# A change to a kernel

A Trainium2 kernel in Tile for eight cores. Each change is traced through the code before it is run; then its result is given, and at the end why.

## The inputs

From the reference program:

~~~python
D_MODEL = 1024
BATCH = 1
SEQ = 256
DEPTH = 1
POOL_WIDTH = D_MODEL // 2
POOL_WINDOWS = (2, 4, 8, 16)
N_POOL_GROUPS = 4
POOL_GROUP = POOL_WIDTH // N_POOL_GROUPS
HEAD_DIM = 64
N_Q_HEADS = (D_MODEL // 2) // HEAD_DIM
N_KV_HEADS = N_Q_HEADS // 4
Q_PER_KV = N_Q_HEADS // N_KV_HEADS
ATTN_WIDTH = N_Q_HEADS * HEAD_DIM
KV_WIDTH = N_KV_HEADS * HEAD_DIM
WINDOW = 128
BLOCK = 128
N_BUCKETS = 32
MAX_DISTANCE = 128
N_EXPERTS = 32
TOP_K = 4
D_FF = D_MODEL
SWIGLU_LIMIT = 7.0
SWIGLU_ALPHA = 1.702
RMS_EPS = 1e-5
IN_WIDTH = POOL_WIDTH + ATTN_WIDTH + 2 * KV_WIDTH + 2 * D_MODEL
SPLITS = (POOL_WIDTH,
          POOL_WIDTH + ATTN_WIDTH,
          POOL_WIDTH + ATTN_WIDTH + KV_WIDTH,
          POOL_WIDTH + ATTN_WIDTH + 2 * KV_WIDTH,
          POOL_WIDTH + ATTN_WIDTH + 2 * KV_WIDTH + D_MODEL)
kernel_name = "hybrid_pool_swa_sink_moe"
_drawn_inputs = setup_float32
def setup_float32(seed: int = 0) -> dict:
    key = jax.random.key(0)
    ks = jax.random.split(key, 20)
    f32 = jnp.float32
    n = lambda k, shape, s: jax.random.normal(k, shape, f32) * s
    return {
        "x": n(ks[0], (BATCH, SEQ, D_MODEL), 1.0),
        "norm1_g": 1.0 + n(ks[1], (DEPTH, D_MODEL), 0.02),
        "w_in": n(ks[2], (DEPTH, D_MODEL, IN_WIDTH), D_MODEL ** -0.5),
        "pool_w": n(ks[3], (DEPTH, N_POOL_GROUPS, POOL_GROUP, POOL_GROUP), POOL_GROUP ** -0.5),
        "pool_scale": 1.0 + n(ks[4], (DEPTH, POOL_WIDTH), 0.02),
        "w_pool_proj": n(ks[5], (DEPTH, POOL_WIDTH, D_MODEL), POOL_WIDTH ** -0.5),
        "sinks": n(ks[6], (DEPTH, N_Q_HEADS), 1.0),
        "w_attn_proj": n(ks[7], (DEPTH, ATTN_WIDTH, D_MODEL), ATTN_WIDTH ** -0.5),
        "w_out": n(ks[8], (DEPTH, D_MODEL, D_MODEL), D_MODEL ** -0.5),
        "norm2_g": 1.0 + n(ks[9], (DEPTH, D_MODEL), 0.02),
        "w_router": n(ks[10], (DEPTH, D_MODEL, N_EXPERTS), D_MODEL ** -0.5),
        "b_router": n(ks[11], (DEPTH, N_EXPERTS), 0.01),
        "w_up": n(ks[12], (DEPTH, N_EXPERTS, D_MODEL, 2 * D_FF), D_MODEL ** -0.5),
        "b_up": n(ks[13], (DEPTH, N_EXPERTS, 2 * D_FF), 0.01),
        "w_down": n(ks[14], (DEPTH, N_EXPERTS, D_FF, D_MODEL), D_FF ** -0.5),
        "b_down": n(ks[15], (DEPTH, N_EXPERTS, D_MODEL), 0.01),
        "rel_bias": n(ks[16], (N_BUCKETS, N_Q_HEADS), 0.5),
        "final_g": 1.0 + n(ks[17], (D_MODEL,), 0.02),
    }
def setup_float32(seed=0):
    import zlib
    import numpy as np
    out = dict(_drawn_inputs(seed))
    spreads = {}
    factors = {'sinks': 2.829, 'b_up': 8.0, 'b_down': 8.0, 'final_g': 2.871}
    for name, (base, spread) in spreads.items():
        noise = np.random.default_rng([zlib.crc32(name.encode()), seed]).standard_normal(out[name].shape)
        drawn = base * np.exp(spread * noise) if base else spread * noise
        out[name] = __import__('jax').numpy.asarray(drawn.astype(out[name].dtype))
    for name, factor in factors.items():
        out[name] = (out[name] * factor).astype(out[name].dtype)
    return out
def setup_inputs():
    return {k: jnp.asarray(v).astype(jnp.bfloat16) for k, v in setup_float32(0).items()}
~~~

## The kernel

This version passes the check below.

~~~python
import math
import numpy as np
import ml_dtypes
from concourse import mybir, bass
G8 = [list(range(8))]
C = ("core_a", "core_b", "hbm")
AF = mybir.ActivationFunctionType
OP = mybir.AluOpType
BF = mybir.dt.bfloat16
F32 = mybir.dt.float32
AX = mybir.AxisListType
def input_shard_spec():
    return {
        "w_up": (None, C, None, None),
        "w_down": (None, C, None, None),
        "b_up": (None, C, None),
        "b_down": (None, C, None),
        "w_attn_proj": (None, None, C),
        "w_pool_proj": (None, None, C),
        "w_out": (None, C, None),
    }
def t5_bucket(dist):
    d = np.maximum(dist, 1).astype(np.float32)
    large = 16 + (np.log(d / 16) / math.log(128 / 16) * 16).astype(np.int32)
    large = np.minimum(large, 31)
    return np.where(dist < 16, dist, large).astype(np.int32)
def constants():
    onehot = np.zeros((33, 384), np.float32)
    for i in range(384):
        if 128 <= i <= 255:
            onehot[t5_bucket(np.array([255 - i]))[0], i] = 1.0
        else:
            onehot[32, i] = 1.0
    band = np.zeros((4, 256, 256), np.float32)
    for g, w in enumerate((2, 4, 8, 16)):
        for s in range(256):
            lo = max(0, s - w + 1)
            band[g, lo : s + 1, s] = 1.0 / min(s + 1, w)
            band[g, s, s] -= 1.0
    b = ml_dtypes.bfloat16
    band = np.concatenate([band[:, 0:128, 0:144], band[:, 128:256, 128:256]], 2)
    return onehot.astype(b), band.astype(b)
def kernel(tc, ins, outs):
    nc = tc.nc
    onehot_np, band_np = constants()
    c_onehot = nc.inline_tensor(onehot_np, name="c_onehot")
    c_band = nc.inline_tensor(band_np, name="c_band")
    skew = nc.dram_tensor("skew_row", [1, 384], BF)
    x = ins["x"][0]
    w_in = ins["w_in"][0]
    out = outs[0][0]
    sb = tc.alloc_tile_pool(name="sb", bufs=1)
    wpool = tc.alloc_tile_pool(name="wp", bufs=8)
    wk = tc.alloc_tile_pool(name="wk", bufs=2)
    ps = tc.alloc_tile_pool(name="ps", bufs=4, space=bass.MemoryType.PSUM)
    tags = ["bk", "acc"]
    def bank(shape, dt=F32):
        t = tags[0]
        tags.append(tags.pop(0))
        return ps.tile(shape, dt, name="bk", tag=t)
    share = {"xs": "b0", "part0": "b0", "wpart": "b0", "xn": "b1", "R1": "b1", "full0": "b1", "hT": "b7", "bu": "b7", "wap": "b8", "bd": "b8", "G1": "b2", "R20": "b2", "wA": "b4", "Y": "b4", "wG": "b5", "t2": "b5", "fin": "b5", "th": "b6", "S": "b6", "wo": "b9", "R21": "b9", "part1": "b10", "M": "b10", "m1": "c1", "m2": "c2", "qk": "c3", "h2": "c3", "pwT": "c4", "P": "c4", "pw": "c5", "h2T": "c5", "wpp": "c6", "wrf": "c6", "BB": "c7", "PG": "c9", "gain2": "c11", "full1": "c1", "part2": "c3", "R22": "c8", "oh": "c8"}
    def st(shape, dt, name):
        return sb.tile(shape, dt, name=name, tag=share.get(name, name))
    warm = st([128, 1], F32, "warm")
    nc.gpsimd.memset(warm[:], 0.0)
    nc.scalar.activation(warm[:], warm[:], AF.Exp)
    SEG = [(0, 0, 128), (512, 2, 64), (768, 3, 64)]
    xs = st([128, 2, 1024], BF, "xs")
    for b in range(2):
        nc.scalar.dma_start(out=xs[:, b, :], in_=x[b * 128 : (b + 1) * 128, :])
    wu_d = ins["w_up"][0]
    wd_d = ins["w_down"][0]
    first = wpool.tile([128, 4, 2048], BF, name="w", tag="w")
    nc.sync.dma_start(out=first[:, 0, 0:1024], in_=wu_d[0][0:128, 0:1024])
    pid = nc.sync.partition_id()
    ones = st([128, 128], BF, "ones")
    nc.gpsimd.memset(ones[:], 1.0)
    def mask(name, pattern, op, base, mul):
        t = st([128, 128], BF, name)
        nc.gpsimd.affine_select(t[:], ones[:], pattern, op, 0.0, base=base, channel_multiplier=mul)
        return t[:]
    mhalf = st([128, 1], F32, "mhalf")
    nc.gpsimd.memset(mhalf[:], -0.5)
    ident = mask("ident", [[-1, 128]], OP.is_equal, 0, 1)
    oh = st([33, 384], BF, "oh")
    nc.scalar.dma_start(out=oh[:], in_=c_onehot[:, :])
    rbw = st([33, 1], BF, "rbw")
    nc.gpsimd.memset(rbw[32:33, :], -1e30)
    nc.sync.dma_start(out=rbw[0:32, :], in_=ins["rel_bias"][:, bass.ds(pid, 1)])
    wA = st([128, 8, 256], BF, "wA")
    wG = st([128, 8, 256], BF, "wG")
    wv = w_in.rearrange("(j p) f -> p j f", p=128)
    nc.sync.dma_start(out=wA[:, :, 0:64], in_=wv[:, :, bass.ds(pid * 64 + 512, 64)])
    nc.sync.dma_start(out=wA[:, :, 64:128], in_=wv[:, :, bass.ds((pid // 4) * 64 + 1024, 64)])
    nc.sync.dma_start(out=wA[:, :, 128:192], in_=wv[:, :, bass.ds((pid // 4) * 64 + 1152, 64)])
    nc.sync.dma_start(out=wA[:, :, 192:256], in_=wv[:, :, bass.ds(pid * 64, 64)])
    rows = st([12, 128], BF, "rows")
    nc.scalar.dma_start(out=rows[0:8, :], in_=ins["norm1_g"][0].rearrange("(j p) -> j p", p=128))
    nc.scalar.dma_start(out=rows[8:12, :], in_=ins["pool_scale"][0].rearrange("(g d) -> g d", d=128))
    BB = st([128, 386], BF, "BB")
    nc.sync.dma_start(out=first[:, 0, 1024:2048], in_=wu_d[0][0:128, 1024:2048])
    sk1 = st([128, 1], BF, "sk1")
    nc.sync.dma_start(out=sk1[:], in_=ins["sinks"][0, bass.ds(pid, 1)].partition_broadcast(128))
    band = st([128, 272], BF, "band")
    pw = st([128, 4, 128], BF, "pw")
    wpp = st([128, 4, 128], BF, "wpp")
    wap = st([64, 8, 128], BF, "wap")
    wo = st([128, 1024], BF, "wo")
    xo = st([128, 256], BF, "xo")
    xo_view = x.rearrange("(a s q) f -> s a q f", a=2, s=8)
    grow = st([4, 256], BF, "grow")
    frow = st([4, 256], BF, "frow")
    wr = st([128, 8, 32], BF, "wr")
    br = st([32, 32], BF, "br")
    wu, wd = [], []
    stream = []
    def piece(out_, in_):
        d = nc.sync.dma_start(out=out_, in_=in_)
        depth = 3 if len(stream) < 12 else 4
        if len(stream) >= depth:
            tc.add_manual_dep(d.ins, stream[-depth].ins.name, mybir.DependencyInfo(mybir.DependencyClass.Sync, mybir.DependencyReason.DATA), reason="throttle")
        stream.append(d)
    def extra(n):
        if n == 1:
            nc.sync.dma_start(out=wG[:, :, 0:128], in_=wv[:, :, bass.ds(pid * 128 + 1280, 128)])
            nc.sync.dma_start(out=band[:], in_=c_band[bass.ds(pid // 2, 1)].rearrange("o p s -> p (o s)"))
        if n == 2:
            nc.sync.dma_start(out=wG[:, :, 128:256], in_=wv[:, :, bass.ds(pid * 128 + 2304, 128)])
        if n == 3:
            nc.sync.dma_start(out=pw[:], in_=ins["pool_w"][0].rearrange("g (p k) d -> (g p) k d", k=4))
        if n == 4:
            nc.sync.dma_start(out=wpp[:], in_=ins["w_pool_proj"][0].rearrange("(g d) f -> d g f", d=128))
        if n == 5:
            nc.sync.dma_start(out=wap[:], in_=ins["w_attn_proj"][0].rearrange("(c r) f -> r c f", r=64))
        if n == 6:
            nc.sync.dma_start(out=wo[:], in_=ins["w_out"][0])
        if n == 6:
            nc.sync.dma_start(out=wr[:], in_=ins["w_router"][0].rearrange("(j p) e -> p j e", p=128))
        for c in {5: (0,), 6: (1,), 7: (2,), 8: (3,)}.get(n, ()):
            nc.sync.dma_start(out=xo[c * 32 : c * 32 + 32, :], in_=xo_view[bass.ds(pid, 1), :, :, c * 256 : c * 256 + 256].rearrange("s a q f -> (s a) q f"))
    def load_up(e, after=lambda n: None):
        halves = []
        for h in range(2):
            t = first if e == 0 and h == 0 else wpool.tile([128, 4, 2048], BF, name="w", tag="w")
            for k in range(4):
                for q in range(2):
                    if e == 0 and h == 0 and k == 0:
                        continue
                    qs = slice(q * 1024, (q + 1) * 1024)
                    piece(t[:, k, qs], wu_d[e].rearrange("(j p) f -> p j f", p=128)[:, 4 * h + k, qs])
                after(4 * h + k + 1)
            halves.append(t)
        wu.append(halves)
    def load_down(e):
        t = wpool.tile([128, 8, 1024], BF, name="w", tag="w")
        wdv = wd_d[e].rearrange("(j p) f -> p j f", p=128)
        for k in range(4):
            if e == 3 and k == 3:
                for js in (slice(0, 4), slice(4, 7), slice(7, 8)):
                    piece(t[:, js, 768:1024], wdv[:, js, 768:1024])
            elif e < 3:
                for q in range(2):
                    piece(t[:, 2 * k + q, :], wdv[:, 2 * k + q, :])
            else:
                piece(t[:, :, k * 256 : (k + 1) * 256], wdv[:, :, k * 256 : (k + 1) * 256])
        wd.append(t)
    load_up(0, extra)
    flipm = mask("flipm", [[1, 128]], OP.is_equal, -127, 1)
    bp = bank([1, 384])
    nc.tensor.matmul(bp[:], rbw[:], oh[:], start=True, stop=True)
    vrow = st([1, 384], BF, "vrow")
    nc.vector.tensor_copy(vrow[:], bp[:])
    nc.scalar.dma_start(out=skew[:, :], in_=vrow[:])
    sk = skew[0, :]
    nc.scalar.dma_start(out=BB[:, 129:385], in_=bass.AP(sk.tensor, sk.offset, [[1, 128], [1, 256]]))
    nc.gpsimd.tensor_copy(BB[:, 128:129], sk1[:])
    nc.gpsimd.tensor_copy(BB[:, 385:386], sk1[:])
    nc.gpsimd.tensor_copy(BB[:, 0:128], BB[:, 257:385])
    ssq = st([128, 2], F32, "ssq")
    xn = st([128, 2, 1024], BF, "xn")
    rs1 = st([128, 2], F32, "rs1")
    hT = st([128, 8, 256], BF, "hT")
    cols = st([128, 12], BF, "cols")
    tp = bank([128, 12], BF)
    nc.tensor.transpose(tp[:], rows[:], ident[0:12, 0:12])
    nc.vector.tensor_copy(cols[:], tp[:])
    g1, psc = cols[:, 0:8], cols[:, 8:12]
    for b in range(2):
        nc.scalar.activation(xn[:, b, :], xs[:, b, :], AF.Square, accum_out=ssq[:, b : b + 1])
        nc.vector.tensor_scalar(rs1[:, b : b + 1], ssq[:, b : b + 1], 1.0 / 1024, 1e-5, OP.mult, OP.add)
        nc.gpsimd.tensor_tensor(rs1[:, b : b + 1], rs1[:, b : b + 1], mhalf[:], OP.pow)
        nc.vector.tensor_scalar(xn[:, b, :], xs[:, b, :], rs1[:, b : b + 1], None, OP.mult)
        tp = bank([128, 8, 128], BF)
        for j in range(8):
            nc.tensor.transpose(tp[:, j, :], xn[:, b, j * 128 : (j + 1) * 128], ident)
        nc.vector.tensor_tensor(hT[:, :, b * 128 : (b + 1) * 128], tp[:], g1.unsqueeze(2).to_broadcast([128, 8, 128]), OP.mult)
    qk = st([64, 2, 256], BF, "qk")
    qp = bank([64, 2, 256])
    for i in range(2):
        for j in range(8):
            nc.tensor.matmul(qp[:, i, :], wA[:, j, i * 64 : i * 64 + 64], hT[:, j, :], start=(j == 0), stop=(j == 7))
    nc.vector.tensor_scalar(qk[:, 0, :], qp[:, 0, :], 0.125, None, OP.mult)
    nc.scalar.copy(qk[:, 1, :], qp[:, 1, :])
    vu = st([128, 2, 128], BF, "vu")
    vp = bank([128, 2, 128])
    for b in range(2):
        for j in range(8):
            nc.tensor.matmul(vp[:, b, :], hT[:, j, b * 128 : (b + 1) * 128], wA[:, j, 128:256], start=(j == 0), stop=(j == 7))
    nc.scalar.copy(vu[:], vp[:])
    nc.gpsimd.dma_start(out=grow[:], in_=ins["norm2_g"][0].rearrange("(c f) -> c f", c=4))
    for lo, c0, f in SEG:
        nc.gpsimd.dma_start(out=frow[:, lo // 4 : lo // 4 + f], in_=ins["final_g"][c0 * 256 : c0 * 256 + 4 * f].rearrange("(c f) -> c f", c=4))
    nc.gpsimd.dma_start(out=br[:], in_=ins["b_router"][0].partition_broadcast(32))
    strict = mask("strict", [[1, 128]], OP.is_gt, 0, -1)
    incl = mask("incl", [[1, 128]], OP.is_ge, 0, -1)
    iota1t = st([128, 2, 64], BF, "iota1")
    nc.gpsimd.iota(iota1t[:], [[0, 2], [1, 64]], base=1, channel_multiplier=0, allow_small_or_imprecise_dtypes=True)
    iota1 = iota1t[:].rearrange("p a b -> p (a b)")
    identf = st([128, 128], F32, "identf")
    nc.gpsimd.tensor_copy(identf[:], ident)
    quad = st([128, 4, 32], F32, "quad")
    nc.gpsimd.tensor_add(quad[:, 0, :], identf[:, 0:32], identf[:, 32:64])
    nc.gpsimd.tensor_add(quad[:, 1, :], identf[:, 64:96], identf[:, 96:128])
    nc.gpsimd.tensor_add(quad[:, 0, :], quad[:, 0, :], quad[:, 1, :])
    for c in range(1, 4):
        nc.gpsimd.tensor_copy(quad[:, c, :], quad[:, 0, :])
    sel = st([4, 4, 128], BF, "sel")
    nc.gpsimd.tensor_copy(sel[:], ident[0:4, 0:4].unsqueeze(2).to_broadcast([4, 4, 128]))
    sel2 = st([4, 4, 128], BF, "sel2")
    nc.gpsimd.tensor_scalar(sel2[:], sel[:], 2.0, None, OP.mult)
    blk = st([4, 4, 32], BF, "blk")
    nc.gpsimd.tensor_copy(blk[:], sel[:, :, 0:32])
    sp = bank([128, 386])
    nc.tensor.matmul(sp[:], flipm, BB[:], start=True, stop=False, skip_group_check=True)
    nc.tensor.matmul(sp[:, 0:128], qk[:, 0, 0:128], qk[:, 1, 0:128], start=False, stop=True, skip_group_check=True)
    nc.tensor.matmul(sp[:, 129:385], qk[:, 0, 128:256], qk[:, 1, :], start=False, stop=True, skip_group_check=True)
    nmx = st([128, 2], F32, "nmx")
    nc.vector.tensor_reduce(nmx[:, 0:1], sp[:, 0:129], AX.X, OP.max, negate=True)
    nc.vector.tensor_reduce(nmx[:, 1:2], sp[:, 129:386], AX.X, OP.max, negate=True)
    pe = st([128, 386], BF, "pe")
    den = st([128, 2], F32, "den")
    nc.scalar.activation(pe[:, 0:129], sp[:, 0:129], AF.Exp, bias=nmx[:, 0:1], accum_out=den[:, 0:1])
    nc.scalar.activation(pe[:, 129:386], sp[:, 129:386], AF.Exp, bias=nmx[:, 1:2], accum_out=den[:, 1:2])
    rden = st([128, 2], F32, "rden")
    nc.vector.reciprocal(rden[:], den[:])
    pn = st([128, 3, 128], BF, "pn")
    nc.vector.tensor_scalar(pn[:, 0, :], pe[:, 0:128], rden[:, 0:1], None, OP.mult)
    nc.vector.tensor_scalar(pn[:, 1:3, :].rearrange("p a b -> p (a b)"), pe[:, 129:385], rden[:, 1:2], None, OP.mult)
    tp = bank([128, 3, 128], BF)
    for i in range(3):
        nc.tensor.transpose(tp[:, i, :], pn[:, i, :], ident)
    pT = st([128, 3, 128], BF, "pT")
    nc.vector.tensor_copy(pT[:], tp[:])
    az = bank([128, 256])
    nc.tensor.matmul(az[64:128, 0:128], vu[:, 0, 64:128], band[:, 0:128], start=True, stop=True, skip_group_check=True)
    nc.tensor.matmul(az[64:128, 128:256], vu[:, 1, 64:128], band[:, 144:272], start=True, stop=False, skip_group_check=True)
    nc.tensor.matmul(az[64:128, 128:144], vu[:, 0, 64:128], band[:, 128:144], start=False, stop=True, skip_group_check=True)
    nc.tensor.matmul(az[0:64, 0:128], vu[:, 0, 0:64], pT[:, 0, :], start=True, stop=True, skip_group_check=True)
    nc.tensor.matmul(az[0:64, 128:256], vu[:, 0, 0:64], pT[:, 1, :], start=True, stop=False, skip_group_check=True)
    nc.tensor.matmul(az[0:64, 128:256], vu[:, 1, 0:64], pT[:, 2, :], start=False, stop=True, skip_group_check=True)
    azs = st([128, 256], BF, "azs")
    nc.vector.tensor_copy(azs[:], az[:])
    G1 = st([128, 8, 256], BF, "G1")
    def exchange(stream, dst, src, **kw):
        with tc.collective(replica_groups=G8, shared_outs=[dst], sems=1, stream=stream) as cc:
            (r,) = cc.sems
            inc = cc.remote_dma_broadcast_einops(dst, src, remote_sem=r, **kw)
            cc.wait_inc(r, inc, acquire=[dst])
    exchange("s0", G1[:], azs[:], repeat="R p f -> S p R f")
    th = st([128, 2, 256], F32, "th")
    gp = bank([128, 2, 256])
    for i in range(2):
        for j in range(8):
            nc.tensor.matmul(gp[:, i, :], wG[:, j, i * 128 : i * 128 + 128], hT[:, j, :], start=(j == 0), stop=(j == 7))
    nc.scalar.activation(th[:], gp[:], AF.Tanh, scale=0.5)
    tp = bank([128, 4, 128], BF)
    for k in range(4):
        nc.tensor.transpose(tp[:, k, :], pw[:, k, :], ident)
    pwT = st([128, 128, 4], BF, "pwT")
    for k in range(4):
        nc.vector.tensor_tensor(pwT[:, :, k].rearrange("d (g p) -> d g p", g=4), tp[:, k, :].rearrange("d (g p) -> d g p", g=4), psc.unsqueeze(2).to_broadcast([128, 4, 32]), OP.mult)
    M = st([128, 8, 128], BF, "M")
    for h in range(2):
        mp = bank([128, 4, 128])
        for k in range(4):
            c = 4 * h + k
            nc.tensor.matmul(mp[64:128, k, :], pwT[:, c * 16 : c * 16 + 16, :].rearrange("d p k -> d (p k)"), wpp[:, c // 2, :], start=True, stop=True)
        nc.scalar.copy(M[64:128, 4 * h : 4 * h + 4, :], mp[64:128])
    ya = bank([128, 256])
    yp = bank([128, 256])
    for c in range(8):
        nc.tensor.matmul(ya[:], wap[:, c, :], G1[0:64, c, :], start=(c == 0), stop=(c == 7))
        nc.tensor.matmul(yp[:], M[64:128, c, :], G1[64:128, c, :], start=(c == 0), stop=(c == 7))
    m1 = st([128, 256], F32, "m1")
    m2 = st([128, 256], F32, "m2")
    mx = st([128, 256], BF, "mx")
    nc.vector.scalar_tensor_tensor(m1[:], th[:, 0, :], 1.0, yp[:], OP.add, OP.mult)
    nc.vector.scalar_tensor_tensor(m2[:], th[:, 1, :], 1.0, ya[:], OP.add, OP.mult)
    nc.vector.tensor_add(mx[:], m1[:], m2[:])
    gain2 = st([128, 256], F32, "gain2")
    gainf = st([128, 256], F32, "gainf")
    for dst, row in ((gain2[:], grow[:]), (gainf[:], frow[:])):
        gb_ = bank([128, 256])
        nc.tensor.matmul(gb_[:], blk[:].rearrange("p a b -> p (a b)"), row, start=True, stop=True)
        nc.scalar.copy(dst, gb_[:])
    bu = st([4, 2048], BF, "bu")
    bd = st([4, 1024], BF, "bd")
    def biases(n):
        if n == 4:
            nc.sync.dma_start(out=bu[:], in_=ins["b_up"][0])
            nc.sync.dma_start(out=bd[:], in_=ins["b_down"][0])
    load_up(1, biases)
    load_down(0)
    load_up(2)
    load_down(1)
    load_up(3)
    load_down(2)
    load_down(3)
    wpart = st([128, 4, 2, 256], BF, "wpart")
    for a in range(2):
        for n in range(2):
            pb = bank([128, 512])
            nc.tensor.matmul(pb[:], mx[:, a * 128 : a * 128 + 128], wo[:, n * 512 : (n + 1) * 512], start=True, stop=True)
            if n == 0:
                nc.vector.tensor_scalar(wpart[:, 0:2, a, :], pb[:].rearrange("p (c f) -> p c f", c=2), 0.5, None, OP.mult)
            else:
                nc.scalar.mul(wpart[:, 2:4, a, :], pb[:].rearrange("p (c f) -> p c f", c=2), 0.5)
    RSP = "R (S q) c a f -> S (c a q) R f"
    def reduce_scatter(src, dst, extra, extra_ident):
        exchange("s1", dst[:], src[:], rearrange=RSP, sizes=dict(q=16))
        acc = bank([128, 256])
        nc.tensor.matmul(acc[:], extra_ident, extra, start=True, stop=False)
        for r in range(8):
            nc.tensor.matmul(acc[:], ident, dst[:, r, :], start=False, stop=(r == 7))
        return acc
    def norm_scale(acc, name):
        sq = st([128, 256], BF, name + "_sq")
        s = st([128, 1], F32, name + "_s")
        nc.scalar.activation(sq[:], acc, AF.Square, accum_out=s[:])
        tot = bank([128, 1])
        nc.tensor.matmul(tot[:], quad[:].rearrange("p c f -> p (c f)"), s[:], start=True, stop=True)
        r = st([128, 1], F32, name + "_r")
        nc.vector.tensor_scalar(r[:], tot[:], 1.0 / 1024, 1e-5, OP.mult, OP.add)
        nc.gpsimd.tensor_tensor(r[:], r[:], mhalf[:], OP.pow)
        return r
    R1 = st([128, 8, 256], BF, "R1")
    acc = reduce_scatter(wpart, R1, xo[:], ident)
    x2 = st([128, 256], F32, "x2")
    nc.vector.tensor_copy(x2[:], acc[:])
    r2 = norm_scale(acc[:], "n2")
    h2 = st([128, 256], F32, "h2")
    nc.vector.scalar_tensor_tensor(h2[:], x2[:], r2[:], gain2[:], OP.mult, OP.mult)
    h2b = st([128, 256], BF, "h2b")
    nc.vector.tensor_copy(h2b[:], h2[:])
    t2 = st([128, 4, 2, 256], BF, "t2")
    exchange("s2", t2[:], h2b[:], repeat="R (c a q) f -> S (R q) c a f", sizes=dict(a=2, c=4))
    wrf = st([128, 8, 32], F32, "wrf")
    nc.gpsimd.tensor_copy(wrf[:], wr[:])
    tpf = bank([128, 2, 128])
    for k in range(2):
        nc.tensor.transpose(tpf[:, k, :], h2[:, k * 128 : (k + 1) * 128], identf[:])
    h2T = st([128, 2, 128], F32, "h2T")
    nc.vector.tensor_copy(h2T[:], tpf[:])
    lp = bank([32, 32])
    for j in range(8):
        nc.tensor.matmul(lp[:], h2T[:, j % 2, (j // 2) * 32 : (j // 2) * 32 + 32], wrf[:, j, :], start=(j == 0), stop=(j == 7))
    lg = st([32, 32], F32, "lg")
    nc.vector.tensor_add(lg[:], lp[:], br[:])
    top = st([32, 8], F32, "top")
    nc.vector.max(top[:], lg[:])
    ntop = st([32, 1], F32, "ntop")
    nc.vector.tensor_scalar(ntop[:], top[:, 0:1], -1.0, None, OP.mult)
    ex = st([32, 32], F32, "ex")
    nc.scalar.activation(ex[:], lg[:], AF.Exp, bias=ntop[:])
    gs = st([32, 32], F32, "gs")
    gsum = st([32, 1], F32, "gsum")
    nc.vector.scalar_tensor_tensor(gs[:], lg[:], top[:, 3:4], ex[:], OP.is_ge, OP.mult, accum_out=gsum[:])
    grc = st([32, 1], F32, "grc")
    nc.vector.reciprocal(grc[:], gsum[:])
    gsb = st([32, 32], F32, "gsb")
    nc.vector.tensor_scalar(gsb[:], gs[:], grc[:], 0.5, OP.mult, OP.mult)
    gt = st([128, 2, 4], F32, "gt")
    exchange("s3", gt[:], gsb[:], rearrange="R (a q) (S e) -> S (R q) a e", sizes=dict(a=2, e=4))
    m = st([128, 2, 4], BF, "m")
    nc.vector.tensor_scalar(m[:], gt[:], 0.0, None, OP.is_gt)
    pp = bank([128, 2, 4])
    for a in range(2):
        nc.tensor.matmul(pp[:, a, :], (strict if a == 0 else incl), m[:, 0, :], start=True, stop=False)
        nc.tensor.matmul(pp[:, a, :], strict, m[:, 1, :], start=False, stop=True)
    pos = st([128, 2, 4], F32, "pos")
    nc.vector.scalar_tensor_tensor(pos[:], pp[:], 1.0, m[:], OP.add, OP.mult)
    cb = bank([1, 4])
    for a in range(2):
        nc.tensor.matmul(cb[:], ones[:, 0:1], m[:, a, :], start=(a == 0), stop=(a == 1))
    most = st([1, 1], mybir.dt.int32, "most")
    nc.vector.tensor_reduce(most[:], cb[:], AX.X, OP.max)
    P = st([128, 4, 2, 64], BF, "P")
    PG = st([128, 4, 2, 128], BF, "PG")
    S = st([128, 4, 2, 128], BF, "S")
    for e in range(4):
        for a in range(2):
            nc.vector.tensor_scalar(P[:, e, a, :], iota1[:, 0:64], pos[:, a, e : e + 1], None, OP.is_equal)
    for e in range(4):
        for a in range(2):
            nc.vector.tensor_scalar(PG[:, e, a, :], iota1, pos[:, a, e : e + 1], gt[:, a, e : e + 1], OP.is_equal, OP.mult)
    tags[:] = ["bk"]
    acc4 = [[ps.tile([128, 2, 2, 128], F32, name="acc", tag="acc") for _ in range(2)] for _ in range(2)]
    ALL = slice(0, 4)
    def gather(onehot):
        xg = wk.tile([128, 8, 64], BF, name="xg")
        gb = bank([128, 8, 64])
        for j in range(8):
            for a in range(2):
                nc.tensor.matmul(gb[:, j, :], t2[:, j // 2, a, j % 2 * 128 : j % 2 * 128 + 128], onehot[:, a, :], start=(a == 0), stop=(a == 1))
        nc.scalar.copy(xg[:], gb[:])
        return xg
    def up(e, xg, w, tag="act", load=None):
        act = wk.tile([128, 2, 256], BF, name="act", tag=tag, bufs=1 if load else 2)
        g = wk.tile([128, 2, 256], BF, name="g")
        t = wk.tile([128, 2, 256], BF, name="t")
        l = wk.tile([128, 2, 256], BF, name="l")
        bks = [bank([128, 512]) for _ in range(2)]
        def mm(j, k):
            for h in range(2):
                cs = slice((2 * k + h) * 512, (2 * k + h + 1) * 512)
                o = bks[k][64 * h : 64 * h + 64, :]
                if j < 0:
                    nc.tensor.matmul(o, sel[:, e, 0:64], bu[:, cs], start=True, stop=False, skip_group_check=True)
                else:
                    nc.tensor.matmul(o, xg[:, j, :], w[j // 4][:, j % 4, cs], start=False, stop=(j == 7), skip_group_check=True)
        for j in range(-1, 8):
            if load and j in (0, 4):
                load(j)
            for k in range(2):
                mm(j, k)
        for k in range(2):
            b_ = bks[k]
            nc.vector.tensor_scalar(g[:, k, :], b_[:, 0::2], 7.0, None, OP.min)
            nc.scalar.activation(t[:, k, :], g[:, k, :], AF.Tanh, scale=0.851)
            nc.vector.tensor_scalar(l[:, k, :], b_[:, 1::2], 7.0, -7.0, OP.min, OP.max)
            nc.vector.scalar_tensor_tensor(l[:, k, :], l[:, k, :], 1.0, g[:, k, :], OP.add, OP.mult)
            nc.vector.scalar_tensor_tensor(act[:, k, :], t[:, k, :], 1.0, l[:, k, :], OP.add, OP.mult)
        return act
    def flip(act, tag="actT"):
        actT = wk.tile([128, 8, 64], BF, name="actT", tag=tag, bufs=2 if tag == "actT" else 1)
        tps = bank([128, 4, 128], BF)
        for k in range(2):
            for i in range(2):
                nc.tensor.transpose(tps[:, 2 * k + i, :], act[:, k, i * 128 : (i + 1) * 128], ident)
        nc.scalar.copy(actT[:].rearrange("p (k h i) s -> p k i h s", k=2, h=2), tps[:].rearrange("p (k i) (h s) -> p k i h s", k=2, h=2))
        return actT
    def down(e, act, w, dst, qs):
        b_ = bank([128, 4, 128])
        def mm(lhsT, r, **kw):
            for h in range(2):
                nc.tensor.matmul(b_[64 * h : 64 * h + 64, qs, :], lhsT, r.rearrange("p (q h i) -> p q h i", q=4, h=2)[:, qs, h, :], skip_group_check=True, **kw)
        mm(sel2[:, e, 0:64], bd[:, :], start=True, stop=False)
        for j in range(8):
            mm(act[:, j, :], w[:, j, :], start=False, stop=(j == 7))
        nc.scalar.copy(dst[:, qs, :], b_[:, qs, :])
    def scatter(s_, y, qs, start=False):
        for a in range(2):
            for qp in range(2):
                lo, hi = max(qs.start, 2 * qp), min(qs.stop, 2 * qp + 2)
                if lo < hi:
                    for h in range(2):
                        d = nc.tensor.matmul(acc4[h][qp][:, a, lo - 2 * qp : hi - 2 * qp, :], s_[64 * h : 64 * h + 64, a, :], y[64 * h : 64 * h + 64, lo:hi, :], start=start and a == 0, stop=True, skip_group_check=True)
        return d
    Y = st([128, 4, 4, 128], BF, "Y")
    def spread(dst, src):
        tb = bank([128, 2, 128], BF)
        for a in range(2):
            nc.tensor.transpose(tb[:, a, :], src[:, a, :], ident)
        nc.scalar.copy(dst, tb[:])
    acts = [up(0, gather(P[:, 0]), wu[0])]
    acts.append(up(1, gather(P[:, 1]), wu[1]))
    for e in range(4):
        spread(S[:, e], PG[:, e])
    down(0, flip(acts[0]), wd[0], Y[:, 0], ALL)
    scatter(S[:, 0], Y[:, 0], ALL, start=True)
    ow = wpool.tile([128, 4, 2048], BF, name="w", tag="w")
    owd = ow[:].rearrange("p a f -> p (a f)").rearrange("p (j f) -> p j f", j=8)
    count = nc.values_load(most[0:1, 0:1], min_val=0, max_val=256)
    with tc.If(count > 64, preferred_fallthrough_block=False):
        for e in range(4):
            pr = wk.tile([128, 2], F32, name="pr")
            nc.vector.tensor_copy(pr[:], pos[:, :, e])
            def reload(j):
                nc.gpsimd.dma_start(out=ow[:], in_=wu_d[e].rearrange("(j p) f -> p j f", p=128)[:, j : j + 4, :])
            with tc.For_i(0, 3):
                nc.vector.tensor_scalar(pr[:], pr[:], -64.0, None, OP.add)
                P2 = wk.tile([128, 2, 64], BF, name="P2")
                PG2 = wk.tile([128, 2, 128], BF, name="PG2")
                for a in range(2):
                    nc.vector.tensor_scalar(P2[:, a, :], iota1[:, 0:64], pr[:, a : a + 1], None, OP.is_equal)
                    nc.vector.tensor_scalar(PG2[:, a, :], iota1, pr[:, a : a + 1], gt[:, a, e : e + 1], OP.is_equal, OP.mult)
                S2 = wk.tile([128, 2, 128], BF, name="S2")
                spread(S2[:], PG2)
                a_ = flip(up(e, gather(P2), [ow, ow], "act2", reload), "actT2")
                nc.gpsimd.dma_start(out=owd, in_=wd_d[e].rearrange("(j p) f -> p j f", p=128))
                Y2 = wk.tile([128, 4, 128], BF, name="Y2", bufs=1)
                down(e, a_, owd, Y2, ALL)
                scatter(S2, Y2, ALL)
    for e in (2, 3):
        xg_ = gather(P[:, e])
        if e == 3:
            a2 = flip(acts[2])
        acts.append(up(e, xg_, wu[e]))
        if e == 2:
            down(1, flip(acts[1]), wd[1], Y[:, 1], ALL)
            scatter(S[:, 1], Y[:, 1], ALL)
    one = st([128, 1], F32, "one")
    nc.gpsimd.memset(one[:], 1.0)
    eps = st([128, 1], F32, "eps")
    nc.gpsimd.memset(eps[:], 1e-5)
    down(2, a2, wd[2], Y[:, 2], ALL)
    a3 = flip(acts[3])
    nc.scalar.activation(warm[:], a3[:, 0, 0:1], AF.Sqrt, scale=0.0, bias=one[:])
    scatter(S[:, 2], Y[:, 2], ALL)
    F = [f for _, _, f in SEG]
    parts = [st([128, 4, 2, f], BF, "part%d" % i) for i, f in enumerate(F)]
    R2 = [st([128, 8, f], BF, "R2%d" % i) for i, f in enumerate(F)]
    mine = [st([128, f + 2], mybir.dt.int16, "mine%d" % i) for i, f in enumerate(F)]
    full0 = st([128, 4, 2, 130], mybir.dt.int16, "full0")
    full1 = st([128, 9, 2, 66], mybir.dt.int16, "full1")
    full = [full0[:], full1[:, 0:4], full1[:, 4:8]]
    sq = st([128, 128], BF, "sq")
    def own(i):
        lo, c0, f = SEG[i]
        b_ = ps.tile([128, f], F32, name="sum", tag="acc" if i == 0 else "bk")
        for c in range(4):
            cb_ = c0 + c * f // 256
            rows_ = slice(cb_ * 32, cb_ * 32 + 32)
            nc.tensor.matmul(b_[c * 32 : c * 32 + 32, :], identf[rows_, rows_], x2[rows_, c * f % 256 : c * f % 256 + f], start=True, stop=False, skip_group_check=True, tile_position=(rows_.start, c * 32))
        return b_
    def collect(i, b_):
        lo, c0, f = SEG[i]
        for r in range(8):
            nc.tensor.matmul(b_[:], ident, R2[i][:, r, :], start=False, stop=(r == 7), skip_group_check=True)
        nc.scalar.activation(sq[:, 0:f], b_[:], AF.Square, accum_out=mine[i][:, f : f + 2].bitcast(F32))
        nc.vector.tensor_mul(mine[i][:, 0:f].bitcast(BF), b_[:], gainf[:, lo // 4 : lo // 4 + f])
        exchange("g%d" % i, full[i], mine[i][:], repeat="R (c a q) f -> S (R q) c a f", sizes=dict(a=2, c=4))
    sums = []
    for q in range(4):
        down(3, a3, wd[3], Y[:, 3], slice(q, q + 1))
        order = [scatter(S[:, 3], Y[:, 3], slice(q, q + 1))]
        for h in range(2):
            src = acc4[h][q // 2][:, :, q % 2, :]
            if q < 2:
                dst = parts[0][:, 2 * q + h, :, :]
            else:
                dst = parts[q - 1][:, 2 * h : 2 * h + 2, :, :].rearrange("p c a f -> p a c f")
                src = src.rearrange("p a (c f) -> p a c f", c=2)
            order.append((nc.scalar.copy if h else nc.vector.tensor_copy)(dst, src))
        if q > 0:
            exchange("r%d" % (q - 1), R2[q - 1][:], parts[q - 1][:], rearrange=RSP, sizes=dict(q=16))
            sums.append(own(q - 1))
    with tc.issue_after(order[0].ins), tc.issue_after(order[1].ins), tc.issue_after(order[2].ins):
        for i in range(3):
            collect(i, sums[i])
    def squares(t, f):
        return t[:, :, :, f : f + 2].bitcast(F32).rearrange("p c a o -> p a (c o)")
    ssum = st([128, 2], F32, "ssum")
    rf = st([128, 2], F32, "rf")
    nc.vector.tensor_reduce(full1[:, 8, :, 64:66].bitcast(F32).rearrange("p a o -> p (a o)"), squares(full0, 128), AX.X, OP.add)
    nc.vector.tensor_reduce(ssum[:], squares(full1, 64), AX.X, OP.add)
    nc.scalar.activation(rf[:], ssum[:], AF.Sqrt, scale=1.0 / 1024, bias=eps[:])
    nc.vector.reciprocal(rf[:], rf[:])
    fin = st([128, 2, 1024], BF, "fin")
    ov = out.rearrange("(a p) d -> p a d", a=2)
    for src, f, c0, a in ((full0[:], 128, 0, 0), (full0[:], 128, 0, 1), (full1[:, 0:8], 64, 512, 0), (full1[:, 0:8], 64, 512, 1)):
        src = src[:, :, a, 0:f].bitcast(BF)
        dst = fin[:, a, c0 : c0 + 512]
        if c0 and a == 0:
            nc.scalar.mul(dst.rearrange("p (c f) -> p c f", f=f), src, rf[:, a : a + 1])
        else:
            nc.vector.tensor_scalar(dst.rearrange("p (c f) -> p c f", f=f), src, rf[:, a : a + 1], None, OP.mult)
        nc.sync.dma_start(out=ov[:, a, c0 : c0 + 512], in_=dst)
    for p_ in (ps, wk, wpool, sb):
        p_.release()
~~~

## The check

Each version is built for the chip and then run in the instruction-level simulator with its race detector on. The run must end, and the outputs must be finite and agree with the reference within bounds. A version can fail by a data race, a semaphore race, a deadlock, NaN or inf, wrong values, a read of memory that it has not written, or a refusal by the build. The simulator fills memory that was never written with NaN and refuses most reads of bytes that still belong to an earlier tile. Tile gives a tile its slot at its first write; tiles of one tag take their slots in the order in which the code first writes them, while other ready work may be reordered; a deadlock over slots is found when the kernel is built.

## Change 1, to the kernel above

~~~diff
--- before.py
+++ after.py
@@ -58,7 +58,7 @@
         t = tags[0]
         tags.append(tags.pop(0))
         return ps.tile(shape, dt, name="bk", tag=t)
-    share = {"xs": "b0", "part0": "b0", "wpart": "b0", "xn": "b1", "R1": "b1", "full0": "b1", "hT": "b7", "bu": "b7", "wap": "b8", "bd": "b8", "G1": "b2", "R20": "b2", "wA": "b4", "Y": "b4", "wG": "b5", "t2": "b5", "fin": "b5", "th": "b6", "S": "b6", "wo": "b9", "R21": "b9", "part1": "b10", "M": "b10", "m1": "c1", "m2": "c2", "qk": "c3", "h2": "c3", "pwT": "c4", "P": "c4", "pw": "c5", "h2T": "c5", "wpp": "c6", "wrf": "c6", "BB": "c7", "PG": "c9", "gain2": "c11", "full1": "c1", "part2": "c3", "R22": "c8", "oh": "c8"}
+    share = {"xs": "b0", "part0": "b0", "wpart": "b0", "xn": "b1", "R1": "b1", "full0": "b1", "hT": "b7", "bu": "b7", "wap": "b8", "bd": "b8", "G1": "b2", "R20": "b2", "wA": "b4", "Y": "b4", "wG": "b5", "t2": "b5", "fin": "b5", "th": "b6", "S": "b6", "wo": "b9", "R21": "b9", "part1": "b10", "M": "b10", "m1": "c1", "m2": "c2", "xsel": "c2", "qk": "c3", "h2": "c3", "pwT": "c4", "P": "c4", "pw": "c5", "h2T": "c5", "wpp": "c6", "wrf": "c6", "BB": "c7", "PG": "c9", "gain2": "c11", "full1": "c1", "part2": "c3", "R22": "c8", "oh": "c8"}
     def st(shape, dt, name):
         return sb.tile(shape, dt, name=name, tag=share.get(name, name))
     warm = st([128, 1], F32, "warm")
@@ -381,6 +381,15 @@
     nc.vector.tensor_scalar(gsb[:], gs[:], grc[:], 0.5, OP.mult, OP.mult)
     gt = st([128, 2, 4], F32, "gt")
     exchange("s3", gt[:], gsb[:], rearrange="R (a q) (S e) -> S (R q) a e", sizes=dict(a=2, e=4))
+    xb = bank([128, 256])
+    for lo, c0, f in SEG:
+        for c in range(4):
+            cb_ = c0 + c * f // 256
+            rows_ = slice(cb_ * 32, cb_ * 32 + 32)
+            nc.tensor.matmul(xb[c * 32 : c * 32 + 32, lo // 4 : lo // 4 + f], identf[rows_, rows_], x2[rows_, c * f % 256 : c * f % 256 + f], start=True, stop=True, skip_group_check=True, tile_position=(rows_.start, c * 32))
+    xsel = st([128, 2, 256], BF, "xsel")
+    nc.vector.tensor_copy(xsel[:, 0, :], xb[:])
+    nc.vector.tensor_sub(xsel[:, 1, :], xb[:], xsel[:, 0, :])
     m = st([128, 2, 4], BF, "m")
     nc.vector.tensor_scalar(m[:], gt[:], 0.0, None, OP.is_gt)
     pp = bank([128, 2, 4])
@@ -525,22 +534,17 @@
     full1 = st([128, 9, 2, 66], mybir.dt.int16, "full1")
     full = [full0[:], full1[:, 0:4], full1[:, 4:8]]
     sq = st([128, 128], BF, "sq")
-    def own(i):
+    def collect(i):
         lo, c0, f = SEG[i]
-        b_ = ps.tile([128, f], F32, name="sum", tag="acc" if i == 0 else "bk")
-        for c in range(4):
-            cb_ = c0 + c * f // 256
-            rows_ = slice(cb_ * 32, cb_ * 32 + 32)
-            nc.tensor.matmul(b_[c * 32 : c * 32 + 32, :], identf[rows_, rows_], x2[rows_, c * f % 256 : c * f % 256 + f], start=True, stop=False, skip_group_check=True, tile_position=(rows_.start, c * 32))
-        return b_
-    def collect(i, b_):
-        lo, c0, f = SEG[i]
+        b_ = bank([128, f])
+        cs = slice(lo // 4, lo // 4 + f)
+        for k in range(2):
+            nc.tensor.matmul(b_[:], ident, xsel[:, k, cs], start=(k == 0), stop=False)
         for r in range(8):
-            nc.tensor.matmul(b_[:], ident, R2[i][:, r, :], start=False, stop=(r == 7), skip_group_check=True)
+            nc.tensor.matmul(b_[:], ident, R2[i][:, r, :], start=False, stop=(r == 7))
         nc.scalar.activation(sq[:, 0:f], b_[:], AF.Square, accum_out=mine[i][:, f : f + 2].bitcast(F32))
         nc.vector.tensor_mul(mine[i][:, 0:f].bitcast(BF), b_[:], gainf[:, lo // 4 : lo // 4 + f])
         exchange("g%d" % i, full[i], mine[i][:], repeat="R (c a q) f -> S (R q) c a f", sizes=dict(a=2, c=4))
-    sums = []
     for q in range(4):
         down(3, a3, wd[3], Y[:, 3], slice(q, q + 1))
         order = [scatter(S[:, 3], Y[:, 3], slice(q, q + 1))]
@@ -554,10 +558,9 @@
             order.append((nc.scalar.copy if h else nc.vector.tensor_copy)(dst, src))
         if q > 0:
             exchange("r%d" % (q - 1), R2[q - 1][:], parts[q - 1][:], rearrange=RSP, sizes=dict(q=16))
-            sums.append(own(q - 1))
     with tc.issue_after(order[0].ins), tc.issue_after(order[1].ins), tc.issue_after(order[2].ins):
         for i in range(3):
-            collect(i, sums[i])
+            collect(i)
     def squares(t, f):
         return t[:, :, :, f : f + 2].bitcast(F32).rearrange("p c a o -> p a (c o)")
     ssum = st([128, 2], F32, "ssum")
~~~

### Trace

1. The hunks, in the diff's order.
- `share` gains `"xsel": "c2"`, so `xsel` takes the slot of `m2`.
- After exchange `s3` comes a new `bank([128, 256])` called `xb`. Twelve fp32 matmuls with `tile_position` write it, then a DVE copy and a DVE subtract fill `xsel` [128, 2, 256] BF.
- `own` is removed. `collect` loses its `b_` argument, takes a `bank([128, f])`, and starts its group with two bf16 matmuls from `xsel`. `skip_group_check` is dropped there.
- `sums` and its append are removed, and the call becomes `collect(i)`.

2. Tag c2. `m2` is [128, 256] F32, 1024 bytes per partition. `xsel` is 2·256·2 = 1024 bytes, so the slot does not grow. The only read of `m2` is `nc.vector.tensor_add(mx[:], m1[:], m2[:])`, long before `xsel` is first written. No other name in `share` maps to c2, so `xsel` keeps the slot until `collect(2)`. Closed.

3. PSUM tags. `bank` alternates bk and acc until `tags[:] = ["bk"]`. One extra call swaps the tags of `pp` and `cb`. Each tag has 4 slots of one bank, eight banks in all. `xb` is [128, 256] F32, 1 KiB, one bank. Does the shift make a cycle with `acc4`? `acc4` needs all four acc slots. Their earlier tiles end in reads that depend on nothing in `acc4`: `xb` in the two DVE writes of `xsel`, `pp` in `pos`, `cb` in `most`. No cycle.

4. The tail slots. Formerly the first sum took acc and the others bk; now all three take bk. The calls come after the four `down(3, ...)`, whose bk tiles end in `nc.scalar.copy(dst[:, qs, :], b_[:, qs, :])`. Those copies wait for no `collect`. `collect(0)` to `collect(2)` wait on R2[0] to R2[2], whose exchanges are issued earlier in the loop. Each `b_` is released by its Square and its `tensor_mul`. No slot deadlock is found, and the removed `own` carried no explicit wait.

5. Values. `xsel[:, 0]` is the bf16 rounding of `xb`, and `xsel[:, 1]` is the bf16 of the remainder. Adding both through `ident` gives x2 to about 16 bits, far finer than the bf16 outputs. Column placement: segment 0 at 0:128, segment 1 at 512//4 = 128 to 192, segment 2 at 768//4 = 192 to 256. `cs` reads the same ranges. The four quadrants times 256 columns are all written, so nothing stale is read.

6. Operands of the new DVE work. `nc.vector.tensor_sub(xsel[:, 1, :], xb[:], xsel[:, 0, :])` has one PSUM input and one SBUF input, and an SBUF output. The Trainium skill's PSUM page allows at most one PSUM tensor input, so this is legal. The read of `xsel[:, 0]` after its DVE write is a same-engine dependency that Tile tracks. The group in `collect` starts at k = 0 and stops at r = 7, over all 128 rows and all of `[128, f]`, so dropping `skip_group_check` leaves a regular group.

7. The twelve matmuls into `xb`, by hand, as (row tile, column tile):
- Segment 0, f = 128: cb_ = c·128//256 = 0, 0, 1, 1. Positions (0,0), (0,32), (32,64), (32,96), columns 0:128.
- Segment 1, f = 64: cb_ = 2 + c·64//256 = 2 each time. Positions (64,0), (64,32), (64,64), (64,96), columns 128:192.
- Segment 2: cb_ = 3. Positions (96,0), (96,32), (96,64), (96,96), columns 192:256.

Bytes are disjoint, and `start=True` on each clears only bits, not earlier data. Sequentially the values would be right.

8. Can two of them meet in one bank and quadrant? All outputs lie in the single bank of `xb`. Quadrant 0 is written from row tiles 0, 64 and 96, quadrant 2 from 32, 64 and 96. In the removed `own`, every segment had its own PSUM tile. Segment 0 there wrote quadrants 0 and 1 from row tile 0, and quadrants 2 and 3 from row tile 32; segments 1 and 2 used one row tile each. So no bank × quadrant had two row tiles within `own`. The new `xb` is the first place where that happens.

9. Does anything order them? They sit on the TensorE queue with no dependency between them: each reads `identf` and `x2`, both ready, and writes disjoint columns. The Trainium skill's tensor engine page says that matmuls in distinct row groups run concurrently, starting about 4 ns apart, though they start and end in program order. (0,0) and (64,0) are four issues apart, each streaming at least 64 fp32 columns, so overlap is easily possible.

10. The Trainium skill's PSUM page says that different row tiles cannot access one PSUM bank at the same time, that software must synchronise them, and that two such writes into one bank × quadrant raise a collision from four fp32 columns up. Here they are 128 and 64 columns wide. Tile gives two TensorE instructions only queue order, which is not enough across row tiles. Elsewhere the kernel keeps row tiles apart: `acc4[h]` has its own tile per 64-row half, and `ya` and `yp` are separate. No printed line separates the row tiles of `xb`.

11. Neighbours. The matmuls in `collect` use all 128 rows, so they add no row-tile pair. The reads of `xb` by DVE depend on all twelve writes, so no cross-engine conflict follows. `issue_after` still covers the PE, DVE and ACT instructions of `collect`.

12. Weighing. Slots, space, values, operand rules and release order close. The one open fault is the PSUM bank conflict: row tiles 0 or 32, then 64 and 96, write the same quadrants of `xb` without ordering. Whether the detector reports disjoint columns on one engine is the remaining uncertainty. The forecast is a failure by a PSUM bank conflict at the matmuls into `xb`, before the outputs are compared.

Verdict before the run: it fails with a data race (chance of passing: 36 in 100).

### Result

The version failed with a data race.

~~~text
concourse.bass_interp.WorkerRaceCondition: Worker process crashed during simulation: 3 (exit code 1), 4 (exit code 1), 5 (exit code 1), 6 (exit code 1), 7 (exit code 1), 8 (exit code 1)
Worker 3 raised bass_rust.PsumBankConflict: PSUM bank conflict (core 2): PE WRITE(bk_578) and the earlier PE WRITE(bk_578) both use PSUM bank 4, partitions 0-31, and nothing orders them: the earlier instruction is PE instruction #246 and engine PE is only synchronized with PE instructions through #243. PSUM collision: two Tensor Engine matmuls from different row tiles (stationary operands at SBUF partitions 0 and 64, tiling mode 32x32) write the same PSUM bank quadrant (partitions 0-31 and 0-31) without ordering. The PE array runs different row tiles of one tiling mode concurrently; on trn2 th [cut]
Prior Instruction I-579 :  PE Matmult out=[dt.float32@bk_578_set:[[256, 32], [1, 128]]] in=[dt.float32@x2_521_set:[[256, 32], [1, 128]], dt.float32@identf_274_set:[[128, 32], [1, 32]]] start_tensor_calc=True stop_tensor_calc=True tile_size=(32, 32) tile_position=(0, 0)  layer=timed_kernel
Current Instruction I-583 :  PE Matmult out=[dt.float32@bk_578_set+128:[[256, 32], [1, 64]]] in=[dt.float32@x2_521_set+16384:[[256, 32], [1, 64]], dt.float32@identf_274_set+8256:[[128, 32], [1, 32]]] start_tensor_calc=True stop_tensor_calc=True tile_size=(32, 32) tile_position=(64, 0)  layer=timed_kernel
Prior Instruction Traceback:
File "kernel.py", line 389, in kernel
nc.tensor.matmul(xb[c * 32 : c * 32 + 32, lo // 4 : lo // 4 + f], identf[rows_, rows_], x2[rows_, c * f % 256 : c * f % 256 + f], start=True, stop=True, skip_group_check=True, tile_position=(rows_.start, c * 32))
~~~

## Trying a fix

Steps 8 to 10 found it: I-579 at tile_position (0, 0) and I-583 at (64, 0) both write partitions 0-31 of bk_578 in PSUM bank 4, unordered. Row tiles that share a quadrant need separate banks, so each segment needs its own tile, as in the removed `own`.

~~~diff
--- before.py
+++ after.py
@@ -382,13 +382,14 @@
     gt = st([128, 2, 4], F32, "gt")
     exchange("s3", gt[:], gsb[:], rearrange="R (a q) (S e) -> S (R q) a e", sizes=dict(a=2, e=4))
-    xb = bank([128, 256])
+    xsel = st([128, 2, 256], BF, "xsel")
     for lo, c0, f in SEG:
+        xb = bank([128, f])
+        cs = slice(lo // 4, lo // 4 + f)
         for c in range(4):
             cb_ = c0 + c * f // 256
             rows_ = slice(cb_ * 32, cb_ * 32 + 32)
-            nc.tensor.matmul(xb[c * 32 : c * 32 + 32, lo // 4 : lo // 4 + f], identf[rows_, rows_], x2[rows_, c * f % 256 : c * f % 256 + f], start=True, stop=True, skip_group_check=True, tile_position=(rows_.start, c * 32))
-    xsel = st([128, 2, 256], BF, "xsel")
-    nc.vector.tensor_copy(xsel[:, 0, :], xb[:])
-    nc.vector.tensor_sub(xsel[:, 1, :], xb[:], xsel[:, 0, :])
+            nc.tensor.matmul(xb[c * 32 : c * 32 + 32, :], identf[rows_, rows_], x2[rows_, c * f % 256 : c * f % 256 + f], start=True, stop=True, skip_group_check=True, tile_position=(rows_.start, c * 32))
+        nc.vector.tensor_copy(xsel[:, 0, cs], xb[:])
+        nc.vector.tensor_sub(xsel[:, 1, cs], xb[:], xsel[:, 0, cs])
     m = st([128, 2, 4], BF, "m")
     nc.vector.tensor_scalar(m[:], gt[:], 0.0, None, OP.is_gt)
~~~

Each segment's tile has its own bank. Segment 0 keeps row tiles 0 and 32 in different quadrants; segments 1 and 2 use one row tile each. Three `bank` calls instead of one leave the tags of `pp` and `cb` as in the failing version, and two DVE reads release each tile before `acc4` needs the slots. The `cs` ranges cover all 256 columns of `xsel`. The remaining risk is a fault in `collect` that the first error hid. Chance of passing: 86 in 100.

The patched version passed the check.

The run confirms that the conflict is gone and that `collect`, the c2 slot and the added `bank` calls pass; the patched version was not run on a chip. The patch cures the fault and keeps the whole change; it gives up only the single `xb` bank and the single copy and subtract. "Row tiles that share a quadrant need separate banks" is too strong: an ordering between them would also satisfy the rule.

## Why change 1 failed

The rule comes from the message and from the Trainium skill's PSUM page: different row tiles of one tiling mode may not write one bank and quadrant at the same time, and software must order them. It goes by bank and quadrant, so disjoint columns do not help, and Tile gives two TensorE instructions queue order only. Before the change, `own` took one PSUM tile per segment. A chip would likely be harmed (not run): the page reports error 1004 at four or more fp32 columns, and these have 64 and 128.

The trace in hindsight. The forecast was right, and by the true cause. Steps 7 to 10 decided it: the row and column tiles set out by hand, the shared quadrants of the single `xb` bank, and the missing order between row tiles. The result settles the doubt of step 12, whether disjoint columns on one engine are reported.

One detail of step 3 is false: counting the `bank` calls, `xb` and `cb` take acc and `pp` takes bk, so `pp` is not an earlier tile of the acc slots. The last four there are `acc`, `tpf`, `xb` and `cb`, whose reads also need nothing from `acc4`, so its conclusion holds. The patched version keeps that `collect` and the c2 slot and passes, which fits steps 2, 4 and 5. Step 4 rests partly on how Tile releases slots.

To carry over. When matmuls with different `tile_position` rows are gathered into one PSUM tile, list row tile and output quadrant for each; two row tiles of one tiling mode on one bank and quadrant need ordering or separate tiles, even with disjoint columns.
